# A change to a kernel

A Trainium2 kernel in Tile. Each change is traced through the code before it is run; then its result is given, and at the end why.

## The inputs

From the reference program:

~~~python
D_MODEL = 1024
BATCH = 1
SEQ = 256
DEPTH = 1
HEAD_DIM = 64
GRID_W = 64
NA_HEADS = 8
NA_KH_MAX = 8
NA_KW = 16
NA_QCB = NA_KW
NA_SPAN = 2 * NA_KW
SW_HEADS = 8
SW_KV_HEADS = 2
SW_WINDOW = 128
SW_BLOCK = 128
T5_BUCKETS = 32
T5_MAX_DIST = 128
FFN_HIDDEN = -(-8 * D_MODEL // (3 * 256)) * 256
A_W = NA_HEADS * HEAD_DIM
B_QW = SW_HEADS * HEAD_DIM
B_KVW = SW_KV_HEADS * HEAD_DIM
IN_WIDTHS = [A_W, A_W, A_W, B_QW, B_KVW, B_KVW, D_MODEL, D_MODEL]
IN_WIDTH = sum(IN_WIDTHS)
IN_SPLITS = list(np.cumsum(IN_WIDTHS)[:-1])
RMS_EPS = 1e-6
NEG_INF = -1e30
CHUNK = 64
MIX_WIDTH = D_MODEL
RET_WIDTH = MIX_WIDTH // 2
RWKV_WIDTH = MIX_WIDTH - RET_WIDTH
RET_HEADS = 4
RET_HEAD_DIM = RET_WIDTH // RET_HEADS
RWKV_HEAD_DIM = 64
RWKV_HEADS = RWKV_WIDTH // RWKV_HEAD_DIM
DECAY_LORA = 64
AAA_LORA = 64
GATE_LORA = 128
RWKV_COLS = 3 * RWKV_WIDTH + DECAY_LORA + AAA_LORA + GATE_LORA
IN_COLS = 4 * RET_WIDTH + RWKV_COLS
N_GROUPS = 4
EXPERTS_PER_GROUP = 8
TOP_K = 2
def setup_inputs(seed=0):
    out = dict(first_inputs(seed))
    for name, value in second_inputs(seed + 1).items():
        if name != "x":
            out[name + "_2"] = value
    return out
def setup_inputs(seed=0):
    import zlib
    import numpy as np
    out = dict(_drawn_inputs(seed))
    spreads = {}
    factors = {'q_norm_a': 3.502,
     'k_norm_a': 3.23,
     'q_norm_b': 4.144,
     'k_norm_b': 4.974,
     'sink_b': 6.514,
     't5_table': 3.097,
     'ret_gn_gain_2': 3.738,
     'rwkv_k_k_2': 3.939,
     'rwkv_gn_gain_2': 7.001,
     'norm2_gain_2': 2.877,
     'b_route_group_2': 8.0,
     'b_route_expert_2': 3.577,
     'final_norm_gain_2': 2.852}
    for name, (base, spread) in spreads.items():
        noise = np.random.default_rng([zlib.crc32(name.encode()), seed]).standard_normal(out[name].shape)
        drawn = base * np.exp(spread * noise) if base else spread * noise
        out[name] = __import__('jax').numpy.asarray(drawn.astype(out[name].dtype))
    for name, factor in factors.items():
        out[name] = (out[name] * factor).astype(out[name].dtype)
    return out
~~~

## The kernel

This version passes the check below. Parts that the changes do not touch are left out, as marked.

~~~python
import math
from contextlib import ExitStack
import numpy as np
import concourse.bass as bass
import concourse.tile as tile
from concourse import mybir
from concourse._compat import with_exitstack
from concourse.masks import make_identity
F32 = mybir.dt.float32
F32R = mybir.dt.float32r
I32 = mybir.dt.int32
AF = mybir.ActivationFunctionType
ALU = mybir.AluOpType
AX = mybir.AxisListType
PSUM = bass.MemoryType.PSUM
DRAM = bass.MemoryType.DRAM
D, T, TT, KC = 1024, 256, 2, 8
H = 8
FF = 2816
# ... lines 20 to 26 stand in the diff
    def tok(name, nk, c0, n, size):
        m = size // n
        plan.extend((name, k, min(m, nk - k), c0, n) for k in range(0, nk, m))
    def feat(name, nk, c0, n, size):
        w = size // nk
        plan.extend((name, 0, nk, c, w) for c in range(c0, c0 + n, w))
    for c0 in (0, 512, 1024, 1536):
        tok("w_in", 8, c0, 512, U1)
    tok("w_in", 8, 2048, 256, U1)
    feat("w_in", 8, 2304, 2048, U1)
    for c0 in (0, 512):
        for b in "ab":
            feat("w_branch_" + b, 4, c0, 512, U1)
    for c0 in (0, 512):
        tok("w_out", 8, c0, 512, U1)
    for c0 in range(0, FF, 256):
        for w in ("w_gate", "w_up"):
            feat(w, 8, c0, 256, U1)
    for c0 in (0, 512):
        tok("w_down", 22, c0, 512, U1)
    for c0, n in ((3584, 256), (2560, 512), (3072, 512), (2048, 512)):
        feat("w_in_2", 8, c0, n, 1024)
    for c0 in range(0, 2048, 512):
        tok("w_in_2", 8, c0, 512, 1024)
    plan.extend(("w_out_2", k, 2, c0, 512) for k4 in (0, 4) for c0 in (0, 512) for k in (k4, k4 + 2))
    return plan
def constants():
    c = {}
    col = np.arange(64)
    start = np.clip(col - 8, 0, 48)[:, None]
    ok = (col[None, :] >= start) & (col[None, :] < start + 16)
    c["na_mask"] = np.tile(np.where(ok, 0.0, NEG).astype(np.float32), (2, 1))
    rel = np.arange(-255, 257)
    n = np.abs(rel)
    large = 8 + (np.log(np.maximum(n, 1) / 8) / np.log(128 / 8) * 8).astype(np.int32)
    bucket = (rel > 0) * 16 + np.where(n < 8, n, np.minimum(large, 15))
    c["t5_hot"] = (np.arange(128)[:, None] == bucket[None, :]).astype(np.float32)
    c["t5_mask"] = np.where(n <= 128, 0.0, NEG).astype(np.float32)
    half = np.arange(64, dtype=np.float32)
    inv = np.float32(10000.0) ** (-half / np.float32(64))
    ang = np.arange(T, dtype=np.float32)[:, None] * inv[None, :]
    cos, sin = np.cos(ang), np.sin(ang)
    rope = np.stack([np.concatenate([cos, cos], 1), np.concatenate([-sin, sin], 1)], 1)
    c["rope"] = np.ascontiguousarray(rope.reshape(TT, 128, 2, 128).transpose(1, 0, 2, 3).astype(np.float32))
    i = np.arange(T)
    key, qry = i[:, None], i[None, :]
    w = []
    for h in range(4):
        lg = math.log(1.0 - 2.0 ** (-5.0 - h))
        same, past = key // 64 == qry // 64, key // 64 < qry // 64
        w.append(np.where(same | past, np.exp(lg * np.abs(qry - key)), 0.0))
    w = np.stack(w)
    w = np.concatenate([w[:, :128], w[:, 128:, 128:]], 2).transpose(1, 0, 2)
    c["ret_w"] = np.ascontiguousarray(w.astype(np.float32))
    s, t = np.arange(128)[:, None], np.arange(128)[None, :]
    same = s // 64 == t // 64
    upto, before = same & (s <= t), same & (s < t)
    cols = [upto * -math.exp(-0.5), before * -math.exp(-0.5),
            np.tile(before[:64, :64], (2, 1)), np.tile(upto[:64, :64], (2, 1))]
    for b in (16, 32):
        cols.append((s // (2 * b) == t // (2 * b)) & (s % (2 * b) < b) & (t % (2 * b) >= b))
    p = np.arange(128)
    for ch in range(4):
        cols.append(np.arange(H)[None, :] == 2 * ch + p[:, None] // 64)
    for ch in range(4):
        cols.append(p[:, None] == 2 * ch + p[None, :] // 64)
    for sgn in (1.0, -1.0):
        for hf in range(2):
            cols.append((p[:, None] // 64 == hf) * sgn)
    cols.append(np.tile(np.eye(16).reshape(1, 256), (128, 1)))
    cols.append(p[:, None] // 16 == np.arange(8)[None, :])
    c["mix"] = np.ascontiguousarray(np.concatenate(cols, 1).astype(np.float32))
    e = np.zeros((128, 204), np.float32)
    e[:, 0:4] = 4 - np.arange(4)
    e[:, 4:36] = 32 - np.arange(32)
    e[:, 36:68] = np.arange(32) - 4096
    e[:, 68:196] = (p[:, None] < p[None, :]) - 4096 * np.eye(128)
    e[:, 196:200] = p[:, None] // 32 == np.arange(4)
    e[:, 200:204] = NEG
    c["moe"] = e
    return c
@with_exitstack
def model(ctx: ExitStack, tc: tile.TileContext, a: dict, out: bass.AP):
    nc = tc.nc
    V, S, G, PE, SP = nc.vector, nc.scalar, nc.gpsimd, nc.tensor, nc.sync
    def pool(name, bufs=1, st=ctx, **k):
# ... lines 113 to 132 left out
    G.memset(mhalf, -0.5)
    ones = cp.tile([128, 128], F32, name="ones")
    nc.gpsimd.memset(ones, 1.0)
    def row_bcast(ap, n, name, p=cp):
        t = p.tile([128, n], F32, name=name)
        SP.dma_start(t, bass.AP(tensor=ap.tensor, offset=ap.offset, ap=[[0, 128], [1, n]]))
        return t
    def rsqrt(ss, n, scale, eps, name, op=ALU.add):
        v = sm.tile([128, n], F32, name=name + "v", bufs=2)
        V.tensor_scalar(v, ss, scale, eps, op0=ALU.mult, op1=op)
# ... lines 143 to 146 left out
        V.tensor_scalar(z.bitcast(I32), v.bitcast(I32), 1, None, op0=ALU.logical_shift_right)
# ... lines 148 to 157 left out
    class Weights:
# ... lines 159 to 163 left out
        def load(self, *key):
            if key not in self.loaded:
                n = key[2] * key[4]
                r = self.loaded[key] = self.raw.tile([128, self.size], F32, name="raw")[:, :n]
                SP.dma_start(r, bass.AP(tensor=a["dense"].tensor, offset=a["dense"].offset + where[key], ap=[[n, 128], [1, n]]))
# ... lines 169 to 179 left out
        def token_major(self, name, nk, c0, n, xh, xl):
            o = [acc(), acc()]
            step = self.size // n
            for k0 in range(0, nk, step):
                m = min(step, nk - k0)
                h, l = self.block(name, k0, m, c0, n)
                for t in range(TT):
                    ts = slice(t * 128, t * 128 + 128)
                    for k in range(m):
                        for i, (x_, w_) in enumerate(((xh, h), (xh, l), (xl, h))):
# ... lines 190 to 192 left out
        def feature_major(self, name, nk, c0, n, xh, xl):
            step = self.size // nk
            for c in range(c0, c0 + n, step):
                h, l = self.block(name, 0, nk, c, step)
                for j in range(step // 128):
# ... lines 198 to 201 left out
                    js = slice(j * 128, j * 128 + 128)
                    for k in range(nk):
                        for i, (x_, w_) in enumerate(((xh, h), (xl, h), (xh, l))):
# ... lines 205 to 207 left out
    def split(src, hi, lo, first=S, second=V):
        if first is S:
            S.activation(hi, src, AF.Copy)
# ... lines 211 to 214 left out
    desc4, desc32, slot = ce[:, 0:4], ce[:, 4:36], ce[:, 36:68]
# ... lines 216 to 218 left out
    def router_operands():
        SP.dma_start(ce, a["moe"])
        SP.dma_start(wr, a["w_route"].rearrange("(k p) e -> p k e", p=128))
        SP.dma_start(br, bass.AP(tensor=a["b_route"].tensor, offset=a["b_route"].offset, ap=[[0, 128], [1, 36]]))
    class Normed:
# ... lines 224 to 230 left out
        def part(self, t, g):
            ts, ks = slice(t * 128, t * 128 + 128), slice(4 * g, 4 * g + 4)
# ... lines 233 to 236 left out
            V.tensor_tensor(z, p.rearrange("p (k q) -> p k q", k=4), self.gain[:, ks, None].to_broadcast([128, 4, 128]),
# ... lines 238 to 241 left out
            S.activation(j, x[:, t, g * 512:(g + 1) * 512], AF.Square, scale=D ** -0.5, accum_out=self.ss[:, t, g:g + 1])
        def factors(self, rows=True):
            v = sm.tile([128, TT], F32, name="nrv", bufs=2)
            V.scalar_tensor_tensor(v, self.ss[:, :, 0], 1e-6, self.ss[:, :, 1], op0=ALU.add, op1=ALU.add)
            if not rows:
                self.rs = sm.tile([128, TT], F32, name="nry", bufs=2)
                G.tensor_tensor(self.rs, v, mhalf.to_broadcast([128, TT]), op=ALU.pow)
                return
            self.rs = newton(v, TT, "nr")
# ... lines 251 to 253 left out
            for t in range(TT):
                V.tensor_scalar(d[:, t], ident, self.rs[:, t:t + 1], None, op0=ALU.mult)
                PE.matmul(p[:, t * 128:(t + 1) * 128], ones, d[:, t], start=True, stop=True)
            S.activation(self.rb, p[:, :T], AF.Copy)
        def times_rows(self, z, o):
            V.tensor_tensor(z, o, self.rb[:, None, :].to_broadcast([128, 2, T]), op=ALU.mult)
# ... lines 260 to 262 left out
    for t in range(TT):
        for g in range(2):
            gs = slice(g * 512, g * 512 + 512)
            SP.dma_start(x[:, t, gs], a["x"][0, t * 128:(t + 1) * 128, gs])
            if t + g == 0:
                SP.dma_start(gains, a["gains"])
# ... lines 269 to 272 left out
    at = pool("attn", 1, b1)
    aw = pool("attw", 2, b1)
    def q8(shape, dt, name):
        return at.tile(shape, dt, name=name, tag="q8", bufs=2)
# ... lines 277 to 289 left out
    SP.dma_start(mask, a["na_mask"])
    def head_norm_rows(o, nh, name, swap=False):
        ss = sm.tile([128, TT, nh], F32, name="hss", bufs=2)
        qs = []
        for t in range(TT):
# ... lines 295 to 297 left out
            f = nm.rs[:, t:t + 1]
            if swap:
                for s in range(2):
                    S.activation(q[:, s::2, :], o3[:, 4 * s:4 * s + 4], AF.Copy, scale=f)
            else:
                S.activation(q, o3, AF.Copy, scale=f)
# ... lines 304 to 306 left out
        rs = rsqrt(ss.rearrange("p t h -> p (t h)"), TT * nh, 1.0 / 64, 1e-6, "h" + name)
        for t in range(TT):
            V.tensor_tensor(qs[t], qs[t], rs[:, t * nh:(t + 1) * nh, None].to_broadcast([128, nh, 64]), op=ALU.mult)
# ... lines 310 to 316 left out
    for s in range(2):
        z = slice((1 - s) * 64, (1 - s) * 64 + 64)
        G.memset(qTa[z, s::2, :], 0.0)
        G.memset(qTb[z, s * 4:s * 4 + 4, :], 0.0)
    def q_rows(c0, pairs):
        return head_norm_rows(wt.token_major("w_in", KC, c0, 512, xh, xl), H, "q", pairs)
    def q_side(qs, qT, gcol, pairs):
        for t, q in enumerate(qs):
# ... lines 325 to 328 left out
            for s in range(2):
                r = slice(s * 64, s * 64 + 64)
                dst = qT[r, s::2, t * 128:(t + 1) * 128] if not pairs else qT[r, 4 * s:4 * s + 4, t * 128:(t + 1) * 128]
                S.activation(dst, p3[r], AF.Copy, scale=hg[r, gcol:gcol + 1])
# ... lines 333 to 340 left out
    def write_rows_a():
        rp = a["rpb_t"]
        SP.dma_start(bass.AP(tensor=rows_a.tensor, offset=rows_a.offset, ap=[[64 * (pitch - 1), 4], [pitch, 64], [1, n_a]]),
                     bass.AP(tensor=rp.tensor, offset=rp.offset, ap=[[32 * 31, 4], [0, 64], [1, n_a]]))
    def t5_operands():
        G.memset(tab, 0.0)
        SP.dma_start(tab[:32], a["t5_table"])
        SP.dma_start(hot, a["t5_hot"])
        SP.dma_start(tmask[:H], bass.AP(tensor=a["t5_mask"].tensor, offset=a["t5_mask"].offset, ap=[[0, 8], [1, 512]]))
    def read_bias_a(t):
        st = at.tile([128, 1025], F32, name="stage", tag="sg_" + "ab"[t])
        SP.dma_start(st, bass.AP(tensor=rows_a.tensor, offset=rows_a.offset + 128 * t * (pitch - 1) + 63,
                                 ap=[[pitch - 1, 128], [1, 1025]]))
        G.tensor_tensor(bias_a[:, t].rearrange("p h (r c) -> p (h r) c", r=4),
                        bass.AP(tensor=st.tensor, offset=st.offset, ap=[st.ap[0], [31, 32], [1, 64]]),
                        mask[:, None, :].to_broadcast([128, 32, 64]), op=ALU.add)
    def write_row_b():
# ... lines 358 to 360 left out
        SP.dma_start(row_b, trow[:H])
    def write_rows_b():
        SP.dma_start(rows_b, bass.AP(tensor=row_b.tensor, offset=row_b.offset, ap=[[0, 128], [1, 4096]]))
    def read_bias_b():
        SP.dma_start(bias_b, bass.AP(tensor=rows_b.tensor, offset=rows_b.offset + 127, ap=[[4095, 128], [512, 8], [1, 384]]))
    def k_rows():
        return head_norm_rows(wt.token_major("w_in", KC, 512, 512, xh, xl), H, "k")
    def k_side(qs):
        for t, q in enumerate(qs):
# ... lines 370 to 372 left out
            S.activation(kTa[:, :, t * 128:(t + 1) * 128], p.rearrange("p (j q) -> p j q", j=4), AF.Copy, scale=hg[:, 1:2])
    def project_va():
        o = wt.token_major("w_in", KC, 1024, 512, xh, xl)
        for t in range(TT):
            S.activation(va[:, t], o[t], AF.Copy, scale=nm.rs[:, t:t + 1])
    def kv_rows():
        o = wt.token_major("w_in", KC, 2048, 256, xh, xl)
        for t in range(TT):
            S.activation(vb[:, t], o[t][:, 128:256], AF.Copy, scale=nm.rs[:, t:t + 1])
        return head_norm_rows(o, 2, "kb")
    def kb_side(qs):
        for t, q in enumerate(qs):
            p = tps()
            PE.transpose(p[:, :128], q, ident)
            S.activation(kTb[:, t * 128:(t + 1) * 128], p[:, :128], AF.Copy, scale=hg[:, 3:4])
# ... lines 388 to 390 left out
    def scores(b, h):
# ... lines 392 to 395 left out
        for t in range(TT):
            PE.matmul(p[:, t * T:(t + 1) * T], qT[:, h, t * 128:(t + 1) * 128], k, start=True, stop=True)
            bias = bias_a[:, t, h] if b == "a" else bias_b[:, h, 128 - 128 * t:384 - 128 * t]
            V.tensor_tensor_reduce(out=sc[:, t], in0=p[:, t * T:(t + 1) * T], in1=bias, scale=1.0,
# ... lines 400 to 412 left out
    def values(b, h, sc, po):
# ... lines 414 to 418 left out
        S.activation(pT, pt.rearrange("p (k q) -> p k q", k=2), AF.Copy)
# ... lines 420 to 426 left out
    def gather_values(b, j):
        po = acc()
        for i, sc in enumerate(pend.pop((b, j))):
# ... lines 430 to 455 left out
    wt.engines = [(S, V), (V, G)]
    fill = [lambda b=b, c0=c0, e=e: gate(b, c0, e) for b, c0 in (("a", 2304), ("b", 3328)) for e in range(0, KC, 2)]
    pairs = [(b, j) for b in "ab" for j in range(4)]
    for i, f in enumerate(fill):
# ... lines 460 to 468 left out
    wt.engines = [(S, V), (S, G)]
    yh = q8([128, KC, T], F32R, "yh")
    yl = q8([128, KC, T], F32R, "yl")
    for g in range(2):
        for (f, oa), (_, ob) in zip(*(wt.feature_major("w_branch_" + b, 4, g * 512, 512, *oT[b]) for b in "ab")):
# ... lines 474 to 477 left out
            G.tensor_tensor(ya, ya, yb, op=ALU.add)
            split(ya, yh[:, e:e + 2, :], yl[:, e:e + 2, :])
    def add_rows(w, nk, xh, xl, then):
        for g in range(2):
            o = wt.token_major(w, nk, g * 512, 512, xh, xl)
            for t in range(TT):
                s = slice(g * 512, g * 512 + 512)
# ... lines 485 to 496 left out
    for f in range(0, NF, 2):
        (_, og), = wt.feature_major("w_gate", KC, f * 128, 256, nm.xh, nm.xl)
        (_, ou), = wt.feature_major("w_up", KC, f * 128, 256, nm.xh, nm.xl)
        sl = fw.tile([128, 2, T], F32, name="sl")
        up = fw.tile([128, 2, T], F32, name="up")
        nm.times_rows(sl, og)
        S.activation(sl, sl, AF.Silu)
        nm.times_rows(up, ou)
        G.tensor_tensor(sl, up, sl, op=ALU.mult)
        split(sl, uh[:, f:f + 2, :], ul[:, f:f + 2, :])
    wt.engines = [(S, V), (S, G)]
# ... lines 508 to 518 left out
    mw = pool("mixw", 2, m1)
# ... lines 520 to 527 left out
    SP.dma_start(cm, a["mix"])
# ... lines 529 to 534 left out
    SP.dma_start(vrow, a["vecs"])
# ... lines 536 to 542 left out
    G.memset(ups[64:128, 0], 0.0)
    G.memset(ups[0:64, 1], 0.0)
    SP.dma_start(ups[0:64, 0], a["rwkv_w_up_2"][0])
    SP.dma_start(ups[64:128, 1], a["rwkv_a_up_2"][0])
    SP.dma_start(gup, a["rwkv_g_up_2"][0])
    w0 = w2([128, 512], "w0")
    SP.dma_start(w0, bass.AP(tensor=a["rwkv_w0_2"].tensor, offset=a["rwkv_w0_2"].offset, ap=[[0, 128], [1, 512]]))
    def shifted(f, c0, nch, m0):
        fs = mw.tile([128, 4, T + 1], F32, name="fs", bufs=1)
        G.memset(fs[:, :nch, 0:1], 0.0)
        for j, o in wt.feature_major("w_in_2", KC, c0, nch * 128, xh, xl):
            nm.times_rows(fs[:, j:j + 2, 1:], o)
            G.tensor_tensor(f[:, j:j + 2], fs[:, j:j + 2, :T], fs[:, j:j + 2, 1:], op=ALU.subtract)
# ... lines 556 to 576 left out
    for t in range(TT):
        o = sps()
        PE.matmul(o, lora[:, 1, t * 128:(t + 1) * 128], gup, start=True, stop=True)
        S.activation(gg[:, t], o, AF.Copy)
    for c in range(4):
        S.activation(sq[:, c], kf[:, c], AF.Square, scale=kk_g[:, c:c + 1])
        G.tensor_scalar(u[:, c], kf[:, c], kk_g[:, c:c + 1], None, op0=ALU.mult)
    for c in range(4):
# ... lines 585 to 590 left out
        S.activation(q3(pinv), o4[:, :, 0], AF.Exp, scale=-1.0)
# ... lines 592 to 602 left out
    half = lambda s: slice(s * 64, s * 64 + 64)
    for c in range(4):
        S.activation(sq[:, c], ag[:, c], AF.Identity, bias=ka1[:, c:c + 1], scale=ka_g[:, c:c + 1])
    G.tensor_tensor(kf, kf, sq, op=ALU.mult)
# ... lines 607 to 610 left out
    S.activation(kn[:H, 0], p[:H, :T], AF.Copy)
# ... lines 612 to 618 left out
    G.tensor_tensor(u, u, ag, op=ALU.mult)
# ... lines 620 to 626 left out
    for t in range(TT):
        uv[t] = r4([128, 2, 512], f"uv{t}")
        G.memset(uv[t], 0.0)
# ... lines 630 to 632 left out
        for s in range(2):
            S.activation(uv[t][half(s), s], p[half(s)], AF.Copy)
# ... lines 635 to 639 left out
    SP.dma_start(rope, a["rope"])
    ret_g = row_bcast(a["ret_gn_gain_2"], 512, "ret_g", mr)
    def rotate(c0):
        o = wt.token_major("w_in_2", KC, c0, 512, xh, xl)
        ys = []
        for t in range(TT):
# ... lines 646 to 648 left out
            o3, f = o[t].rearrange("p (h d) -> p h d", h=4), nm.rs[:, t:t + 1]
            for i in range(2):
                V.scalar_tensor_tensor(z[:, :, i * 64:(i + 1) * 64], o3[:, :, (1 - i) * 64:(2 - i) * 64], f,
                                       sn[:, None, i * 64:(i + 1) * 64].to_broadcast([128, 4, 64]), op0=ALU.mult, op1=ALU.mult)
            V.scalar_tensor_tensor(y, o3, f, cs[:, None, :].to_broadcast([128, 4, 128]), op0=ALU.mult, op1=ALU.mult)
            G.tensor_tensor(y, y, z, op=ALU.add)
            ys.append(y)
        return ys
    def rotated(ys, dst, scale):
        for t in range(TT):
# ... lines 659 to 661 left out
            S.activation(dst[:, :, t * 128:(t + 1) * 128], p.rearrange("p (h q) -> p h q", h=4), AF.Copy, scale=scale)
    def project_values():
        o = wt.token_major("w_in_2", KC, 1024, 512, xh, xl)
        for t in range(TT):
            S.activation(rv[:, t], o[t], AF.Copy, scale=nm.rs[:, t:t + 1])
    def project_gate():
        o = wt.token_major("w_in_2", KC, 1536, 512, xh, xl)
        for t in range(TT):
            S.activation(rg[:, t], o[t], AF.Silu, scale=nm.rs[:, t:t + 1])
            G.tensor_tensor(rg[:, t], rg[:, t], ret_g, op=ALU.mult)
# ... lines 672 to 683 left out
    for g in range(2):
        for t in range(TT):
            et[g, t] = mw.tile([128, 4, 64], F32, name="et", bufs=4)
            om = sps()
            for s in range(2):
# ... lines 689 to 691 left out
                tq = slice(t * 128 + s * 64, t * 128 + s * 64 + 64)
# ... lines 693 to 696 left out
                am = mw.tile([128, 4, 64], F32, name="am")
                V.tensor_tensor(am, o3[:, :, 0:64], smask[:, None, 0:64].to_broadcast([128, 4, 64]), op=ALU.mult)
                V.tensor_tensor(sc[t][:, s, 4 * g:4 * g + 4], o3[:, :, 64:128], smask[:, None, 64:128].to_broadcast([128, 4, 64]), op=ALU.mult)
                G.tensor_copy(et[g, t][b], am[b])
# ... lines 701 to 703 left out
            S.activation(rr[:, g, t], om[:, :T].rearrange("p (j v) -> p j v", j=4), AF.Copy)
            for s in range(2):
                SP.dma_start(lt_d[2 * g + t, :, s, :4096].rearrange("j (p q) -> p j q", q=64), et[g, t][half(s)])
    for t in range(TT):
        bkt[t] = r4([128, 2, 512], f"bkt{t}")
        for s in range(2):
# ... lines 710 to 712 left out
            S.activation(bkt[t][:, s], p, AF.Copy)
    rq = r4([128, 4, T], "rq")
    rotated(rq_rows, rq, 1.0)
    lb = mw.tile([128, 16, 16], F32, name="lb", bufs=1)
    xb = mw.tile([128, 16, 16], F32, name="xb", bufs=1)
    tb = mw.tile([128, 256], F32, name="tb", bufs=1)
    x_d = dram.tile([128, 256], F32, name="x_d")
    SP.dma_start(lb, bass.AP(tensor=lt_d.tensor, offset=lt_d.offset, ap=[[1040, 128], [64, 16], [1, 16]]))
    V.tensor_copy(xb, eye.rearrange("p (i j) -> p i j", i=16))
    for s in range(15):
        n, m = 15 - s, s + 1
        z = tb[:, :n * m].rearrange("p (i j) -> p i j", i=n)
        V.tensor_tensor(z, lb[:, s, m:, None].to_broadcast([128, n, m]), xb[:, s:m, :m].to_broadcast([128, n, m]), op=ALU.mult)
        V.tensor_tensor(xb[:, m:, :m], xb[:, m:, :m], z, op=ALU.add)
    SP.dma_start(x_d, xb.rearrange("p i j -> p (i j)"))
# ... lines 728 to 742 left out
    def coupling(lv, g, t):
        e = em[:, 2 * g + t]
        for f in range(2):
            G.tensor_tensor(e[:, :, half(f)], et[g, t], lmask[:, lv:lv + 1, half(f)].to_broadcast([128, 4, 64]), op=ALU.mult)
    for c in chains:
        coupling(0, *c)
    for g, t in chains:
        xc = mw.tile([128, 4, 16], F32, name="xc")
        SP.dma_start(xc, bass.AP(tensor=x_d.tensor, offset=x_d.offset + (2 * g + t) * 8192, ap=[[16, 128], [2048, 4], [1, 16]]))
        xi = xis[g, t] = mw.tile([128, 4, 128], F32, name="xi", bufs=4)
        (V if t else G).tensor_tensor(xi.rearrange("p j (b q) -> p j b q", q=16), xc[:, :, None, :].to_broadcast([128, 4, 8, 16]),
                                      bmask[:, None, :, None].to_broadcast([128, 4, 8, 16]), op=ALU.mult)
    for lv in range(2):
        for g, t in chains:
            if lv == 0:
# ... lines 758 to 760 left out
                S.activation(yi[t][:, g], p.rearrange("p (j q) -> p j q", j=4), AF.Copy)
            pp[g, t] = w2([128, 4, 128], "pp")
            S.activation(pp[g, t], four(em[:, 2 * g + t], xis[g, t]), AF.Copy)
# ... lines 764 to 770 left out
    w_g, w_u, w_d = (a[n + "_2"][0] for n in ("w_gate", "w_up", "w_down"))
    rings, turn, ahead = [], [], {}
    pieces = ((0, 512), (512, 384), (896, 128))
    by_piece = [(w_d.tensor.name, e, 1) for e in range(28, 32)]
    def rows_of(w, e, c):
        v = w[e] if isinstance(e, int) else w[bass.ds(e, 1)].rearrange("o r f -> (o r) f")
        if w is not w_d:
# ... lines 778 to 782 left out
    def expert_rows(w, e, c):
        key = w.tensor.name, e, c
        if key not in ahead:
            v = rows_of(w, e, c)
            r = rings[len(turn) % RING].tile([128, 2048], F32, name="mw")
            turn.append(key)
            ahead[key] = r.rearrange("p (k f) -> p k f", k=v.shape[1])
            if key not in by_piece:
                SP.dma_start(ahead[key], v)
        return ahead[key]
    loads = [(w, 4 * q + e, c) for q in range(8) for w in (w_g, w_u, w_d) for c in range(2) for e in range(4)]
    def prefetch():
        for key in loads[:len(rings)]:
# ... lines 796 to 800 left out
    def more_rings(n, st=ctx):
        for _ in range(n):
            rings.append(pool(f"ring{len(rings)}", 1, st, side="right"))
        prefetch()
    def centred_rows(y, o, nh, d, eps, name, gain, quick):
        z = w2([128, nh, d], "cz")
        m = sm.tile([128, nh], F32, name=name + "m", bufs=2)
        V.tensor_reduce(m, o, axis=AX.X, op=ALU.add)
        V.tensor_scalar(m, m, -1.0 / d, None, op0=ALU.mult)
        V.tensor_tensor(y, o, m[:, :, None].to_broadcast([128, nh, d]), op=ALU.add)
        S.activation(z, y, AF.Square)
        V.tensor_reduce(m, z, axis=AX.X, op=ALU.add)
        v = sm.tile([128, nh], F32, name=name + "v", bufs=2)
        V.tensor_scalar(v, m, 1.0 / d, eps, op0=ALU.mult, op1=ALU.add)
        if quick:
            rs = sm.tile([128, nh], F32, name=name + "y", bufs=2)
            G.tensor_tensor(rs, v, mhalf.to_broadcast([128, nh]), op=ALU.pow)
        else:
            rs = newton(v, nh, name)
        V.tensor_tensor(y, y, rs[:, :, None].to_broadcast([128, nh, d]), op=ALU.mult)
        V.tensor_tensor(y, y, gain, op=ALU.mult)
    gn = row_bcast(a["rwkv_gn_gain_2"], 512, "gn", mp)
    mw = pool("ret_w", 1, mret)
    rw = mw.tile([128, 4, 384], F32, name="ret_w")
    SP.dma_start(rw, a["ret_w"])
    mixh = xt_p.tile([128, KC, T], F32R, name="mixh", tag="xh")
    mixl = xt_p.tile([128, KC, T], F32R, name="mixl", tag="xl")
    def to_mixed(y, t, k0):
# ... lines 829 to 831 left out
        ts = slice(t * 128, t * 128 + 128)
        split(p.rearrange("p (k q) -> p k q", k=4), mixh[:, k0:k0 + 4, ts], mixl[:, k0:k0 + 4, ts])
    state, yr, bv = {}, {}, {}
    def recur(t, fill=()):
# ... lines 836 to 841 left out
        for s in range(2):
            j = 2 * t + s
            b = half(1 - s)
            tq = slice(t * 128 + s * 64, t * 128 + s * 64 + 64)
# ... lines 846 to 862 left out
            if j < 3:
                new = mp.tile([128, 4, 64], F32, name="state", bufs=2)
                o = sps()
                for h in range(H):
                    hs = slice(h * 64, h * 64 + 64)
# ... lines 868 to 874 left out
                if j < 2:
                    decayed = mp.tile([128, 4, 64], F32, name="decayed", bufs=1)
                    G.tensor_tensor(decayed, new, pend[:, :, j + 1:j + 2].to_broadcast([128, 4, 64]), op=ALU.mult)
                state[j + 1] = new, decayed
            for h in range(H):
                hs = slice(h * 64, h * 64 + 64)
# ... lines 881 to 886 left out
        for s in range(2):
            G.tensor_tensor(bv[t][half(s)].rearrange("p (h d) -> p h d", h=H), uv[t][half(s), s].rearrange("p (h d) -> p h d", h=H),
                            bonus[half(s), t, :, None].to_broadcast([64, H, 64]), op=ALU.mult)
        G.tensor_tensor(bv[t], bv[t], gg[:, t], op=ALU.mult)
        G.tensor_tensor(gg[:, t], gg[:, t], gn, op=ALU.mult)
    ro = [acc(), acc()]
    for h in range(4):
        o = sps()
        hs = slice(h * 128, h * 128 + 128)
        PE.matmul(o[:, :T], rk[:, h, :128], rq[:, h, :], start=True, stop=True)
        PE.matmul(o[:, T:T + 128], rk[:, h, 128:], rq[:, h, 128:], start=True, stop=True)
        z = w2([128, 512], "rs")
# ... lines 899 to 903 left out
    for t in range(TT):
        y = w2([128, 512], "rety")
        S.activation(y, ro[t], AF.Copy)
# ... lines 907 to 909 left out
    more_rings(RINGS[0])
    mret.close()
    more_rings(RINGS[1])
# ... lines 913 to 916 left out
        V.tensor_tensor(y, y, bv[t], op=ALU.add)
# ... lines 918 to 920 left out
    def mix_out(k0, g, t):
# ... lines 922 to 926 left out
        ts = slice(t * 128, t * 128 + 128)
        for k in range(2):
            for i, (x_, w_) in enumerate(((mixh, h), (mixh, l), (mixl, h))):
# ... lines 930 to 935 left out
    more_rings(RINGS[2])
# ... lines 937 to 944 left out
    more_rings(RINGS[3], me)
# ... lines 946 to 953 left out
    for t, blocks in ((0, ((4, 0), (6, 0), (4, 1))), (1, ((4, 0), (6, 0), (4, 1))), (0, ((6, 1),)), (1, ((6, 1),))):
        for k0, g in blocks:
            mix_out(k0, g, t)
            if k0 == 6:
                s = slice(g * 512, g * 512 + 512)
# ... lines 959 to 962 left out
    for t in range(TT):
        V.scalar_tensor_tensor(lg[:, t], pl[t][:, :36], nm.rs[:, t:t + 1], br, op0=ALU.mult, op1=ALU.add)
    dn.close()
    ew = pool("moew", 1, me)
    more_rings(RINGS[4], me)
# ... lines 968 to 973 left out
    V.tensor_reduce(gm, gl, axis=AX.X, op=ALU.max)
    for t in range(TT):
        V.scalar_tensor_tensor(gw[:, t], gl[:, t], gm[:, t:t + 1], desc4, op0=ALU.is_equal, op1=ALU.mult)
    V.tensor_reduce(gi, gw, axis=AX.X, op=ALU.max)
    for t in range(TT):
        V.scalar_tensor_tensor(pen[:, t], gw[:, t], gi[:, t:t + 1], neg4, op0=ALU.not_equal, op1=ALU.mult)
    V.tensor_tensor(elm.rearrange("p t (g e) -> p t g e", e=8), el.rearrange("p t (g e) -> p t g e", e=8),
                    pen[:, :, :, None].to_broadcast([128, TT, 4, 8]), op=ALU.add)
    top, at2, i2, above, asg = wide("top", 8), wide("at2"), wide("i2", 8), wide("above"), wide("asg")
# ... lines 983 to 990 left out
    V.tensor_scalar(tied, tied, 64.0, None, op0=ALU.mult)
# ... lines 992 to 1002 left out
    def places(q, pos):
        oh = mo.tile([128, TT, 4, CAP], F32, name="oh")
        for t in range(TT):
            last = V.tensor_tensor(oh[:, t], pos[:, t, 4 * q:4 * q + 4, None].to_broadcast([128, 4, CAP]),
                                   slot[:, None, :].to_broadcast([128, 4, CAP]), op=ALU.is_equal)
        return oh, last
    oh, first = places(0, placed)
    S.activation(pos, placed, AF.Copy)
    with tc.issue_after(first.ins):
# ... lines 1012 to 1014 left out
        V.tensor_tensor(ge, gl, gm[:, :, None].to_broadcast([128, TT, 4]), op=ALU.subtract)
        S.activation(ge, ge, AF.Exp)
        gp = v2("gp")
        V.tensor_reduce(gp, ge, axis=AX.X, op=ALU.add)
        V.reciprocal(gp, gp)
        wsm = sm.tile([128, TT, 4], F32, name="wsm", bufs=1)
        V.tensor_tensor(wsm[:, :, 0], top[:, :, 1], top[:, :, 0], op=ALU.subtract)
        S.activation(wsm[:, :, 1], wsm[:, :, 0], AF.Exp)
        V.tensor_scalar(wsm[:, :, 0], wsm[:, :, 1], 1.0, None, op0=ALU.add)
        V.reciprocal(wsm[:, :, 0], wsm[:, :, 0])
        V.tensor_tensor(wsm[:, :, 2], wsm[:, :, 0], gp, op=ALU.mult)
        V.tensor_tensor(wsm[:, :, 3], wsm[:, :, 1], wsm[:, :, 2], op=ALU.mult)
        wm = wide("wm")
        for t in range(TT):
            V.tensor_scalar(wm[:, t], at2[:, t], low[:, t:t + 1], wsm[:, t, 3:4], op0=ALU.is_ge, op1=ALU.mult)
            V.scalar_tensor_tensor(wm[:, t], above[:, t], wsm[:, t, 2:3], wm[:, t], op0=ALU.mult, op1=ALU.add)
        most = sm.tile([128, 1], F32, name="most", bufs=1)
        V.tensor_reduce(most, p2[:, 0:32], axis=AX.X, op=ALU.max)
        most_i = sm.tile([128, 1], I32, name="most_i", bufs=1)
        V.tensor_copy(most_i, most)
    pst.close()
    ps_y = pool("psy", 1, space=PSUM)
    ps_g = pool("psg", 3, space=PSUM)
    ps_t = pool("pst", 1, space=PSUM)
    def strided(z):
        v = z.rearrange("p t (c q k) -> p t c k q", c=2, k=4)
        return lambda t, c, k: v[:, t, c, k]
    def gather(z, cols, xg, c):
        n = xg.shape[2]
        step = 512 // n
        for k0 in range(0, 4, step):
            p = ps_g.tile([128, 512], F32, name="gu")
            for i in range(step):
                for t in range(TT):
                    PE.matmul(p[:, i * n:(i + 1) * n], z(t, c, k0 + i), cols(t), start=(t == 0), stop=(t == 1))
            k = 4 * c + k0
            V.tensor_tensor(xg[:, k:k + step], p.rearrange("p (i s) -> p i s", i=step),
                            gains[:, 4 * KC + k:4 * KC + k + step, None].to_broadcast([128, step, n]), op=ALU.mult)
    def hidden(gate, up, f, pw):
        sl = pw.tile([128, 512], F32, name="sl")
        S.activation(sl, gate, AF.Silu, scale=f)
        hq = pw.tile([128, 4, 128], F32, name="hq")
        V.scalar_tensor_tensor(hq, up.rearrange("p (q c) -> p c q", c=4), f, sl.rearrange("p (q c) -> p c q", c=4),
                               op0=ALU.mult, op1=ALU.mult)
        p = ps_t.tile([128, 512], F32, name="pt")
        for c in range(4):
            PE.transpose(p[:, c * 128:(c + 1) * 128], hq[:, c], ident)
        hT = pw.tile([128, 4, 128], F32, name="hT")
        S.activation(hT, p.rearrange("p (c s) -> p c s", c=4), AF.Copy)
        return hT
    def slot_side(cols, wcols, mask, pw):
        p = ps_t.tile([128, 512], F32, name="pt")
        for t in range(TT):
            PE.transpose(p[:, t * 128:(t + 1) * 128], cols(t), ident)
        n = wcols(0).shape[1]
        for i, c in enumerate((wcols, lambda t: nm.rs[:, t:t + 1])):
            for t in range(TT):
                PE.matmul(p[:, T + i * n:T + i + n], cols(t), c(t), start=(t == 0), stop=(t == 1))
        oT_ = pw.tile([128, T], F32R, name="ohT")
        S.activation(oT_, p[:, :T], AF.Copy)
        sw = sm.tile([128, 2], F32, name="sw", bufs=2)
        if mask is None:
            V.tensor_copy(sw, p[:, T:T + 2])
        else:
            j = sm.tile([128, 4], F32, name="swj", bufs=2)
            V.scalar_tensor_tensor(j, p[:, T:T + n], 1.0, mask, op0=ALU.mult, op1=ALU.mult, accum_out=sw[:, 0:1])
            V.tensor_copy(sw[:, 1:2], p[:, T + n:T + n + 1])
        return oT_, sw
    def weighted(y, sw, pw):
        n = y.shape[1]
        yh_ = pw.tile([128, 512], F32R, name="ywh")[:, :n]
        yl_ = pw.tile([128, 512], F32R, name="ywl")[:, :n]
        S.activation(yh_, y, AF.Copy, scale=sw[:, 0:1])
        V.scalar_tensor_tensor(yl_, y, sw[:, 0:1], yh_.bitcast(F32), op0=ALU.mult, op1=ALU.subtract)
        return yh_, yl_
    yacc = [[ps_y.tile([128, 512], F32, name=f"yacc{t}{i}") for i in range(2)] for t in range(TT)]
    x_rows = strided(x)
    for q in range(NE // 4):
        last = q == NE // 4 - 1
        cols = lambda t: oh[:, t].rearrange("p e s -> p (e s)")
        xg = ew.tile([128, KC, 128], F32, name="xg")
        pg = {}
        for n, w in (("g", w_g), ("u", w_u)):
            pg[n] = ps_g.tile([128, 512], F32, name="gu")
            for c in range(2):
# ... lines 1100 to 1107 stand in the diff
        hT = hidden(pg["g"], pg["u"], sw[:, 1:2], ew)
        if not last:
            oh, _ = places(q + 1, pos)
        else:
            g_fin = ew.tile([128, D], F32, name="g_fin", tag="xg")
            for c in range(2):
                d = ew.tile([128, 4, 128], F32, name="hq")
                p = ps_t.tile([128, 512], F32, name="pt")
                for k in range(4):
                    V.tensor_scalar(d[:, k], ident, gains[:, 5 * KC + 4 * c + k:5 * KC + 4 * c + k + 1], None, op0=ALU.mult)
                    PE.matmul(p[:, k * 128:(k + 1) * 128], ones, d[:, k], start=True, stop=True)
                S.activation(g_fin[:, c * 512:(c + 1) * 512], p, AF.Copy)
        if last:
            break
        py = [ps_g.tile([128, 512], F32, name="gu") for _ in range(2)]
        for c in range(2):
            ws = [expert_rows(w_d, 4 * q + e, c) for e in range(4)]
            for k in range(2):
                for i in range(2):
                    for e in range(4):
                        PE.matmul(py[i][32 * e:32 * e + 32], hT[:, 2 * c + k, 32 * e:32 * e + 32],
                                  ws[e][:, k, i * 512:(i + 1) * 512], start=(c + k == 0), stop=(c == 1 and k == 1),
                                  tile_position=(0, 32 * e))
        for i in range(2):
            yh_, yl_ = weighted(py[i], sw, ew)
            for t in range(TT):
                for n, z in enumerate((yh_, yl_)):
                    PE.matmul(yacc[t][i], oT_[:, t * 128:(t + 1) * 128], z, start=(q == 0 and n == 0), stop=(q == NE // 4 - 2 and n == 1))
    ws = [[expert_rows(w_d, 28 + e, c) for e in range(4)] for c in range(2)]
    for c0, n in pieces[1:]:
        for e in range(4):
            SP.dma_start(ws[1][e][:, :, c0 - 512:c0 - 512 + n], w_d[28 + e].rearrange("(p k) f -> p k f", k=4)[:, :, c0:c0 + n])
    fin, fing = (rings[(len(loads) + i) % RING].tile([128, 2048], F32, name="mw").rearrange("p (t d) -> p t d", t=2) for i in range(2))
    ss = sm.tile([128, TT, len(pieces)], F32, name="ssf", bufs=1)
    v = sm.tile([128, TT], F32, name="nrv", bufs=2)
    for i in range(2):
# ... lines 1144 to 1155 stand in the diff
                S.activation(j[:, :n], z, AF.Square, scale=D ** -0.5, accum_out=ss[:, t, i:i + 1])
        if i == 1:
# ... lines 1158 to 1170 stand in the diff
        if short:
            ys = [ew.tile([128, 512], F32, name="ywh")[:, :n]]
            S.activation(ys[0], py, AF.Copy, scale=sw[:, 0:1])
        else:
            ys = weighted(py, sw, ew)
        for t in range(TT):
            for z in ys:
# ... lines 1178 to 1187 stand in the diff
        of = spare[:, 512:1024].rearrange("p (t s) -> p t s", t=2)
        slots = spare[:, 1024:1024 + T]
        left, wleft = (spare2[:, 64 * i:64 * i + 64].rearrange("p (t e) -> p t e", t=2) for i in range(2))
        tmp = spare2[:, 128:192].rearrange("p (t e) -> p t e", t=2)
        V.memset(extra, 0.0)
        V.tensor_copy(left, pos)
        V.tensor_copy(wleft, wm)
        for j in range(T // CAP):
            V.tensor_scalar(slots[:, j * CAP:(j + 1) * CAP], slot, float((j + 1) * CAP), None, op0=ALU.add)
        def rows(w, e, c, i):
            r = rings[i].tile([128, 2048], F32, name="mw")
            v = rows_of(w, e, c)
            r = r.rearrange("p (k f) -> p k f", k=v.shape[1])
# ... lines 1201 to 1207 stand in the diff
                gather(x_rows, lambda t: of[:, t], xg, c)
            for m in range(2):
                ms = slice(m * 128, m * 128 + 128)
                oT_, sw = slot_side(lambda t: of[:, t, ms], lambda t: wleft[:, t, 0:1], None, ew)
                for w in (wg, wu):
                    p = ps_g.tile([128, 512], F32, name="gu")
                    for k in range(KC):
                        PE.matmul(p, xg[:, k, ms], w[k // 4][:, k % 4], start=(k == 0), stop=(k == KC - 1))
                    if w is wg:
                        V.tensor_copy(gate, p)
                hT = hidden(gate, p, sw[:, 1:2], ew)
                for i in range(2):
                    py = ps_g.tile([128, 512], F32, name="gu")
                    for c in range(4):
                        PE.matmul(py, hT[:, c], wd[c // 2][:, c % 2, i * 512:(i + 1) * 512], start=(c == 0), stop=(c == 3))
                    yh_, yl_ = weighted(py, sw, ew)
                    for t in range(TT):
                        p = ps_t.tile([128, 512], F32, name="pt")
                        for n, z in enumerate((yh_, yl_)):
                            PE.matmul(p, oT_[:, t * 128:(t + 1) * 128], z, start=(n == 0), stop=(n == 1))
                        xs = extra[:, t, i * 512:(i + 1) * 512]
                        V.tensor_tensor(xs, xs, p, op=ALU.add)
            for z in (left, wleft):
                V.tensor_copy(tmp[:, :, 1:], z[:, :, 1:])
# ... lines 1232 to 1248 stand in the diff
    row = lambda n: ins[n].reshape(-1, 128)
    ins["vecs"] = np.concatenate([row(n + "_2") for n in ("rwkv_mu", "rwkv_a0", "rwkv_k_k", "rwkv_k_a", "rwkv_r_k")])
    ins["gains"] = np.concatenate([ins.pop(n)[0].reshape(KC, 128).T for n in ("norm_mix", "norm_ffn", "norm1_gain_2")]
                                  + [ins["norm2_gain_2"][0].reshape(KC, 128).T,
                                     ins.pop("norm2_gain_2")[0].reshape(2, 128, 4).transpose(1, 0, 2).reshape(128, KC),
                                     ins.pop("final_norm_gain_2").reshape(KC, 128).T]
                                  + [np.tile(ins.pop(n)[0], 2)[:, None] for n in ("q_norm_a", "k_norm_a", "q_norm_b", "k_norm_b")], 1)
    rpb = np.transpose(ins.pop("rpb_a")[0], (2, 0, 1))
    pad = np.zeros(48, rpb.dtype)
    ins["rpb_t"] = np.concatenate([pad] + [rpb[:, 7 - r:11 - r].reshape(-1) for r in range(4)] + [pad])
    blocks = []
    for name, k0, nk, c0, n in dense_plan():
        w = ins[name][0][k0 * 128:(k0 + nk) * 128, c0:c0 + n]
        blocks.append(w.reshape(nk, 128, n).transpose(1, 0, 2).reshape(-1))
    ins["dense"] = np.concatenate(blocks)
    for name in {b[0] for b in dense_plan()}:
        del ins[name]
    ins["w_route"] = np.concatenate([ins.pop("w_route_group_2")[0], ins.pop("w_route_expert_2")[0]], 1)
    ins["b_route"] = np.concatenate([ins.pop("b_route_group_2")[0], ins.pop("b_route_expert_2")[0]])
    return ins
def kernel(**inputs):
# ... lines 1270 to 1276 stand in the diff
        model(tc, aps, out)
    r = run_bass_kernel_spmd(nc, [arrays], core_ids=[0])
    return r.results[0]["out_0_dram"].reshape(1, T, D)
~~~

## The check

Each version is built for the chip and then run in the instruction-level simulator with its race detector on. The run must end, and the outputs must be finite and agree with the reference within bounds. A version can fail by a data race, a semaphore race, a deadlock, NaN or inf, wrong values, a read of memory that it has not written, or a refusal by the build. The simulator fills memory that was never written with NaN and refuses most reads of bytes that still belong to an earlier tile. Tile gives a tile its slot at its first write; tiles of one tag take their slots in the order in which the code first writes them, while other ready work may be reordered; a deadlock over slots is found when the kernel is built.

## Change 1, to the kernel above

~~~diff
--- before.py
+++ after.py
@@ -20,7 +20,7 @@
 U1 = 1024
 NEG = -1e30
 RAW, PARTS = 3, 3
-RINGS = 4, 3, 2, 6, 7
+RINGS = 4, 3, 2, 6, 9
 RING = sum(RINGS)
 def dense_plan():
     plan = []
@@ -1100,8 +1100,7 @@
                 if n == "g":
                     gather(x_rows, cols, xg, c)
                 ws = [expert_rows(w, 4 * q + e, c) for e in range(4)]
-                order = [(k, e) for e in range(4) for k in range(4)] if q == 0 else [(k, e) for k in range(4) for e in range(4)]
-                for k, e in order:
+                for k, e in ((k, e) for k in range(4) for e in range(4)):
                     PE.matmul(pg[n][32 * e:32 * e + 32], xg[:, 4 * c + k, 32 * e:32 * e + 32], ws[e][:, k],
                               start=(c + k == 0), stop=(c == 1 and k == 3), tile_position=(0, 32 * e))
         oT_, sw = slot_side(cols, lambda t: wm[:, t, 4 * q:4 * q + 4], own, ew)
@@ -1144,12 +1143,12 @@
         for t in range(TT):
             c = slice(i * 512, i * 512 + 512)
             V.tensor_tensor(fin[:, t, c], x[:, t, c], yacc[t][i], op=ALU.add)
-    def squares(i):
+    def squares(i, quick):
         c0, n = pieces[i]
         for t in range(TT):
             z = fin[:, t, c0:c0 + n]
-            j = ew.tile([128, 512], F32, name="sl")
-            if i == 1:
+            j = ew.tile([128, 512], F32, name="sl" if t else "hq")
+            if i == 2 and t == 1:
                 V.tensor_tensor_reduce(out=j[:, :n], in0=z, in1=z, scale=1.0 / D, scalar=0.0, op0=ALU.mult, op1=ALU.add,
                                        accum_out=ss[:, t, i:i + 1])
             else:
@@ -1158,13 +1157,14 @@
             V.scalar_tensor_tensor(v, ss[:, :, 0], 1e-6, ss[:, :, 1], op0=ALU.add, op1=ALU.add)
         elif i == 2:
             V.tensor_tensor(v, v, ss[:, :, 2], op=ALU.add)
-        (V if i == 2 else G).tensor_tensor(fing[:, :, c0:c0 + n], fin[:, :, c0:c0 + n],
-                                           g_fin[:, None, c0:c0 + n].to_broadcast([128, TT, n]), op=ALU.mult)
+        if i < 2:
+            (G if quick else V).tensor_tensor(fing[:, :, c0:c0 + n], fin[:, :, c0:c0 + n],
+                                              g_fin[:, None, c0:c0 + n].to_broadcast([128, TT, n]), op=ALU.mult)
     for i, (c0, n) in enumerate(pieces):
         c_ = slice(c0 % 512, c0 % 512 + n)
         py = ps_g.tile([128, 512], F32, name="gu")[:, :n]
-        for e in range(4):
-            for k in range(4):
+        for k in range(4):
+            for e in range(4):
                 PE.matmul(py[32 * e:32 * e + 32], hT[:, k, 32 * e:32 * e + 32], ws[c0 // 512][e][:, k, c_],
                           start=(k == 0), stop=(k == 3), tile_position=(0, 32 * e))
         short = n <= 128
@@ -1178,10 +1178,10 @@
                 o_ = oT_[:, t * 128:(t + 1) * 128]
                 PE.matmul(yacc[t][i % 2][:, :n], o_.bitcast(F32) if short else o_, z, start=z is ys[0], stop=z is ys[-1])
             V.tensor_tensor(fin[:, t, c0:c0 + n], fin[:, t, c0:c0 + n], yacc[t][i % 2][:, :n], op=ALU.add)
-        squares(i)
+        squares(i, i == 0)
     many = nc.values_load(most_i[0:1, 0:1], min_val=0, max_val=T)
     with tc.If(many > CAP):
-        extra, xg, spare, spare2 = (rings[i].tile([128, 2048], F32, name="mw") for i in range(1, 5))
+        extra, xg, spare, spare2 = (rings[i].tile([128, 2048], F32, name="mw") for i in range(2, 6))
         extra = extra.rearrange("p (t d) -> p t d", t=2)
         xg = xg.rearrange("p (k s) -> p k s", k=KC)
         gate = spare[:, :512]
@@ -1201,7 +1201,7 @@
             SP.dma_start(r, v)
             return r
         with tc.For_i(0, NE, 1) as e:
-            wg, wu, wd = ([rows(w, e, c, 5 + 2 * i + c) for c in range(2)] for i, w in enumerate((w_g, w_u, w_d)))
+            wg, wu, wd = ([rows(w, e, c, 6 + 2 * i + c) for c in range(2)] for i, w in enumerate((w_g, w_u, w_d)))
             for t in range(TT):
                 V.tensor_scalar(of[:, t], slots, left[:, t, 0:1], None, op0=ALU.is_equal)
             for c in range(2):
@@ -1232,17 +1232,16 @@
                 V.tensor_copy(z[:, :, 0:NE - 1], tmp[:, :, 1:])
         V.tensor_tensor(fin, fin, extra, op=ALU.add)
         for i in range(len(pieces)):
-            squares(i)
+            squares(i, False)
     rs = sm.tile([128, TT], F32, name="nry", bufs=2)
     G.tensor_tensor(rs, v, mhalf.to_broadcast([128, TT]), op=ALU.pow)
-    for t in range(TT):
-        for i in range(2):
-            c = slice(i * 512, i * 512 + 512)
-            if t == 0:
-                S.activation(fing[:, t, c], fing[:, t, c], AF.Copy, scale=rs[:, t:t + 1])
-            else:
-                V.tensor_scalar(fing[:, t, c], fing[:, t, c], rs[:, t:t + 1], None, op0=ALU.mult)
-            SP.dma_start(out[t * 128:(t + 1) * 128, c], fing[:, t, c])
+    c0 = pieces[2][0]
+    for t in range(TT):
+        V.tensor_scalar(fing[:, t, 512:c0], fing[:, t, 512:c0], rs[:, t:t + 1], None, op0=ALU.mult)
+        V.scalar_tensor_tensor(fing[:, t, c0:], fin[:, t, c0:], rs[:, t:t + 1], g_fin[:, c0:], op0=ALU.mult, op1=ALU.mult)
+        SP.dma_start(out[t * 128:(t + 1) * 128, 512:], fing[:, t, 512:])
+        S.activation(fing[:, t, :512], fing[:, t, :512], AF.Copy, scale=rs[:, t:t + 1])
+        (S if t else SP).dma_start(out[t * 128:(t + 1) * 128, :512], fing[:, t, :512])
     me.close()
 def layouts(ins):
     ins = dict(ins)
@@ -1270,7 +1269,7 @@
     import concourse.bacc as bacc
     from concourse.bass_utils import run_bass_kernel_spmd
     arrays = {k: np.ascontiguousarray(v) for k, v in {**layouts({k: np.asarray(v) for k, v in inputs.items()}), **constants()}.items()}
-    nc = bacc.Bacc("TRN2", target_bir_lowering=False, num_devices=1)
+    nc = bacc.Bacc("TRN2", target_bir_lowering=False, num_devices=1, dynamic_dma_scratch_size=1024)
     aps = {k: nc.dram_tensor(k, v.shape, mybir.dt.from_np(v.dtype), kind="ExternalInput").ap() for k, v in arrays.items()}
     out = nc.dram_tensor("out_0_dram", (T, D), F32, kind="ExternalOutput").ap()
     with tile.TileContext(nc) as tc:
~~~

### Trace

1. Hunks in the diff's order.
- `RINGS` ends in 9, not 7, so `RING` goes from 22 to 24. Each ring pool holds one [128, 2048] F32 tile, 8192 bytes per partition.
- The gate and up matmuls of q == 0 take the (k, e) order that the other trips had. They touch bank `pg[n]` in four 32-partition slices.
- `squares` gains `quick`. Its scratch `j` alternates between ew tags "hq" and "sl". Only piece 2, t = 1 uses the reduce on V, and fing is written for i < 2 only.
- The final `py` loop is swapped to k outside, e inside.
- The calls become `squares(i, i == 0)`, and in the If `squares(i, False)`.
- Overflow tiles move from rings 1..4 to 2..5, and weight rows from 5..10 to 6..11.
- The output tail is rewritten, with one DMA on the scalar queue.
- `dynamic_dma_scratch_size=1024` is added.

2. Ring turns. `loads` has 8*3*2*4 = 192 keys, 24 per q. Within a q the code calls w_g c0 e0..3, w_g c1, then w_u, then w_d, the same order as `loads`. With `rings[len(turn) % RING]`, q = 0 takes turns 0..23 and rings 0..23. In q = 1, turn 24 takes ring 0, held by w_g e0 c0, whose readers are q = 0 gate matmuls already written in the code. Middle trip q = 4: turn 96, ring 0, the same pattern. In q = 7, turns 168..175 are w_g in rings 0..7, 176..183 w_u in 8..15, 184..191 w_d in 16..23. Every new tile waits only on matmuls that stand earlier, so no cycle over slots appears. The body of `prefetch` (796-800) is left out; its printed head takes `loads[:len(rings)]`, at most 24 keys, all of q = 0.

3. fin and fing. (192 + i) % 24 gives rings 0 and 1, formerly 16 and 17. Their previous tiles are w_g of experts 28 and 29, c = 0, last read in the q = 7 gate loop. The first fin write, `fin[:, t, c] = x + yacc`, comes after that loop. The w_d tiles still needed sit in 16..23. No tile is evicted while a later instruction needs it.

4. Do overflow tiles hit fin or fing? `range(2, 6)` gives 2, 3, 4, 5. `6 + 2 * i + c` gives 6..11. With the old indices ring 1 would be fing, but the new ones avoid it. Rings 2..11 held w_g and w_u of q = 7, finished before. Within the If the two sets are disjoint, and each holds bufs = 1 with one tile per trip.

5. Matmul order in one bank. With (k, e), trip 1 is k=0, e=0 with `start=(c + k == 0)` true on partitions 0..31; then e=1 starts on 32..63, and so on; then k=1 accumulates. Four groups are open in one bank. The Trainium skill's PSUM page says that on trn2 the first matmul clears the written bits of the bank only on the quadrants it writes. Each e has its own quadrant, so start at e=3 leaves e=0's partial sum alone. These are column tiles of one row position, `tile_position=(0, 32 * e)`, which may share a bank. At the last trip, k=3, e=3, c=1, each group has had eight products. For `py`, k=0..3 gives start at 0 and stop at 3 for each e. Sound.

6. Scratch `j`. For t=0 the tag is "hq", for t=1 "sl". Both are 512 F32, equal in bytes to the existing `hq` [128,4,128] and `sl`. At q = 7, "hq" is used by `hidden`, then `d` for c=0, then `d` for c=1, then `j`. The readers of the second `d` are the `ones` matmuls, written before the pieces; `hidden`'s hq was read by transposes. `j` is never read. In the If, `hidden` takes both tags again after squares, and `squares(i, False)` follows. All in code order.

7. ss and v. Pieces 0 and 1 fill `ss[:, t, 0]` and `[.., 1]` by ACT Square with scale D**-0.5, giving x²/D. Piece 2 at t=0 is ACT, t=1 is V with scale 1/D; same quantity. v takes columns 0 and 1 plus 1e-6 at i=1 and column 2 at i=2. All six entries are written before reading. In the If, i=1 rewrites v afresh, so nothing is added twice.

8. Is every column of fing written once before the DMA? pieces[2][0] = 896. `squares(0)` writes 0..511 by G, `squares(1)` writes 512..895 by V. The tail scales 512..895, then writes 896..1023 from `fin * rs * g_fin`, then DMAs 512..1023. ACT scales :512 and the second DMA sends it. Per t this is 384 + 128 + 512 = 1024 columns. On the overflow path fin is updated and fing redone for i = 0 and 1, while columns 896.. read the new fin directly. No column is scaled twice by rs or misses the gain.

9. g_fin is now read after the If. It lives under ew tag "xg". The If's `xg` is a ring tile, and `hidden`, `slot_side` and `weighted` take sl, hq, hT, ohT, ywh, ywl. Nothing printed takes tag "xg" after g_fin, and `me.close()` comes after the tail. The bytes stay.

10. Operand legality. The final `scalar_tensor_tensor` has three SBUF operands, all on 128 partitions from 0, with a [128,1] scalar; no quadrant differs. G works only on SBUF. `S.dma_start` is an HWDGE queue. The four output DMAs cover disjoint halves of disjoint rows, so nothing depends on their order. Each reads fing after its writers through Tile's tracked dependencies.

11. Space. Two rings add 16384 bytes. The scratch, by the SBUF page 16 KiB by default, becomes 1024 bytes if the argument counts bytes per partition, freeing 15360. Net growth is 1024 bytes. Pool sizes at 509-550 and the moe stage are partly left out, so the full total cannot be formed; whether 1 KiB was spare stays open.

12. Does something need the scratch? The carveout holds SWDGE descriptor rings. Every printed `dma_start` is on SP or S, dynamic `bass.ds(e, 1)` loads included, and these are HWDGE. The hidden lines may hold a gpsimd DMA; no printed line shows one. A minimum for the argument is not something the Trainium skill says.

13. Weighing. No printed line yields a race, a stale read or a wrong value. The riskiest new access is fin and fing in rings 0 and 1 beside the overflow tiles, closed by `range(2, 6)` and `6 + 2 * i + c`. What remains is a build refusal over the extra 1 KiB or the small scratch. The forecast is a pass, with that refusal as the chief alternative.

Verdict before the run: it passes the check (chance of passing: 82 in 100).

### Result

The version passed the check. It also gave the right result on a Trainium2 chip.

## Why change 1 passed

A near version deadlocked:

~~~text
DeadlockException: Deadlock detected!
Tile mw_7995 (needed by I-7999, InstMemset from kernel.py::1192) is waiting for a slot of tag 'mw' (without tag= or offset=, a tile's tag is its name) of pool 'ring1' (bufs=1); all of that tag's slots are held by mw_7880.
If the tiles on a line above must be live at the same time, raise bufs= for their tag or give some of them another tag.
  line 1275, in kernel: with tile.TileContext(nc) as tc:
~~~

From that version to this one:

~~~diff
--- before.py
+++ after.py
@@ -1182,5 +1182,5 @@
     many = nc.values_load(most_i[0:1, 0:1], min_val=0, max_val=T)
     with tc.If(many > CAP):
-        extra, xg, spare, spare2 = (rings[i].tile([128, 2048], F32, name="mw") for i in range(1, 5))
+        extra, xg, spare, spare2 = (rings[i].tile([128, 2048], F32, name="mw") for i in range(2, 6))
         extra = extra.rearrange("p (t d) -> p t d", t=2)
         xg = xg.rearrange("p (k s) -> p k s", k=KC)
@@ -1202,5 +1202,5 @@
             return r
         with tc.For_i(0, NE, 1) as e:
-            wg, wu, wd = ([rows(w, e, c, 5 + 2 * i + c) for c in range(2)] for i, w in enumerate((w_g, w_u, w_d)))
+            wg, wu, wd = ([rows(w, e, c, 6 + 2 * i + c) for c in range(2)] for i, w in enumerate((w_g, w_u, w_d)))
             for t in range(TT):
                 V.tensor_scalar(of[:, t], slots, left[:, t, 0:1], None, op0=ALU.is_equal)
~~~

The riskiest point is where `fin` and `fing` land. `RINGS = 4, 3, 2, 6, 9` makes `RING` 24. `rings[(len(loads) + i) % RING]` with 192 loads then gives rings 0 and 1; with 22 it gave rings 16 and 17, which kept the old indices `range(1, 5)` and `5 + 2 * i + c` clear.

`fing` must stay live across `tc.If(many > CAP)`: the output tail still scales it and sends it by DMA. Each ring pool has one slot for its tag. `range(2, 6)` therefore puts `extra`, `xg`, `spare` and `spare2` in rings 2 to 5, and `6 + 2 * i + c` puts the weight rows in 6 to 11, clear of `spare2` in ring 5.

The near version took `extra` from ring 1. Its first write, `V.memset(extra, 0.0)`, is the `InstMemset` in the message, waiting for tag 'mw' of pool 'ring1' (bufs=1), held by `mw_7880`. That holder is likely `fing`; the message gives only its id. Its later readers, in the tail, need what `squares(i, False)` rewrites in the same If from `fin` after `extra` is added, and so depend on the memset; the slot cannot be freed before it.

The rule comes from the code's one-slot pools and the message. The build meets it whether or not the branch would be taken at run time.

The trace in hindsight. The forecast was right. Step 4 decided it, with step 3's ring numbers: 192 % 24 = 0 and 193 % 24 = 1 place `fin` and `fing`, and "With the old indices ring 1 would be fing" is exactly the near version's deadlock. Recounted: 24 keys per q, turns 168 to 191 in rings 0 to 23 at q = 7, overflow tiles in 2 to 5, rows in 6 to 11. Step 2 left the body of `prefetch` unseen, step 11 guessed the unit of `dynamic_dma_scratch_size=1024`, and step 12 depended on hidden lines for the absence of a gpsimd DMA. The result settles that the space sufficed and that this scratch size was accepted; it does not settle the unit.

To carry over. When a ring count changes and tiles are placed by an index modulo that count, recompute where the long-lived tiles land and compare those pools with every fixed ring index used while they are live, inside conditional blocks too.
